# A change to a kernel

A Trainium2 kernel in Tile for eight cores. Each change is traced through the code before it is run; then its result is given, and at the end why.

## The inputs

From the reference program:

~~~python
D_MODEL = 1024
BATCH = 1
SEQ = 1024
DEPTH = 1
DEC_BATCH = 1
DEC_SEQ = 512
PAST_LEN = 128
GRID_W = 64
N_MEM = 256
EPS = 1e-6
POOL_GROUPS = 4
POOL_GROUP_DIM = D_MODEL // 8
POOL_WIDTH = POOL_GROUPS * POOL_GROUP_DIM
POOL_WINDOWS = (2, 4, 8, 16)
N_HEADS = 8
N_KV_HEADS = 2
HEAD_DIM = 64
ATTN_WIDTH = N_HEADS * HEAD_DIM
KV_WIDTH = N_KV_HEADS * HEAD_DIM
AXIS_DIM = HEAD_DIM // 2
ROPE_THETA = 10000.0
Q_BLOCK = 128
N_X_HEADS = 4
X_HEAD_DIM = D_MODEL // 8
X_WIDTH = N_X_HEADS * X_HEAD_DIM
N_BRANCH = 3
BRANCH_WIDTH = 512
IN_WIDTHS = (POOL_WIDTH, POOL_WIDTH, ATTN_WIDTH, KV_WIDTH, KV_WIDTH, ATTN_WIDTH, X_WIDTH, X_WIDTH, N_BRANCH * D_MODEL)
IN_DIM = 2 * POOL_WIDTH + 2 * ATTN_WIDTH + 2 * KV_WIDTH + 2 * X_WIDTH + N_BRANCH * D_MODEL
kernel_name = "hybrid_pool_gqa_xattn_gated_encoder"
_drawn_inputs = setup_float32
def setup_float32(seed: int = 0) -> dict:
    key = jax.random.key(0)
    ks = jax.random.split(key, 20)
    f32 = jnp.float32
    nrm = lambda k, shape, s: (jax.random.normal(k, shape, f32) * s).astype(f32)
    return {
        "x_prompt": nrm(ks[0], (BATCH, SEQ, D_MODEL), 1.0),
        "x_sample": nrm(ks[1], (DEC_BATCH, DEC_SEQ, D_MODEL), 1.0),
        "mem_prompt": nrm(ks[2], (BATCH, N_MEM, D_MODEL), 1.0),
        "mem_sample": nrm(ks[3], (DEC_BATCH, N_MEM, D_MODEL), 1.0),
        "ln_pre": 1.0 + nrm(ks[4], (D_MODEL,), 0.02),
        "ln_post": 1.0 + nrm(ks[5], (D_MODEL,), 0.02),
        "ln_mem": 1.0 + nrm(ks[6], (D_MODEL,), 0.02),
        "w_in": nrm(ks[7], (D_MODEL, IN_DIM), D_MODEL ** -0.5),
        "b_merge": nrm(ks[8], (N_BRANCH, D_MODEL), 0.01),
        "q_norm": 1.0 + nrm(ks[9], (HEAD_DIM,), 0.02),
        "k_norm": 1.0 + nrm(ks[10], (HEAD_DIM,), 0.02),
        "w_pool": nrm(ks[11], (POOL_GROUPS, POOL_GROUP_DIM, POOL_GROUP_DIM), POOL_GROUP_DIM ** -0.5),
        "pool_scale": 1.0 + nrm(ks[12], (POOL_WIDTH,), 0.1),
        "w_mem_kv": nrm(ks[13], (D_MODEL, 2 * X_WIDTH), D_MODEL ** -0.5),
        "w_branch": nrm(ks[14], (N_BRANCH, BRANCH_WIDTH, D_MODEL), BRANCH_WIDTH ** -0.5),
        "w_out": nrm(ks[15], (D_MODEL, D_MODEL), D_MODEL ** -0.5),
    }
def setup_float32(seed=0):
    import zlib
    import numpy as np
    out = dict(_drawn_inputs(seed))
    spreads = {}
    factors = {'ln_pre': 2.683,
     'ln_post': 10.634,
     'ln_mem': 8.0,
     'b_merge': 23.477,
     'q_norm': 8.0,
     'k_norm': 8.0}
    for name, (base, spread) in spreads.items():
        noise = np.random.default_rng([zlib.crc32(name.encode()), seed]).standard_normal(out[name].shape)
        drawn = base * np.exp(spread * noise) if base else spread * noise
        out[name] = __import__('jax').numpy.asarray(drawn.astype(out[name].dtype))
    for name, factor in factors.items():
        out[name] = (out[name] * factor).astype(out[name].dtype)
    return out
def setup_inputs():
    return {k: jnp.asarray(v).astype(jnp.bfloat16) for k, v in setup_float32(0).items()}
~~~

## The kernel

This version passes the check below.

~~~python
import numpy as np
import ml_dtypes
from concourse import bass, mybir
from concourse.libnrt import PhysicalAddress, get_dma_mask_from_physical, logical_to_physical_core_id
from concourse.kernels.custom_comms.operand import DstId, remote_transfer
F32, BF, FH = mybir.dt.float32, mybir.dt.bfloat16, mybir.dt.float16
ACT = mybir.ActivationFunctionType
ALU = mybir.AluOpType
AX = mybir.AxisListType
EPS = 1e-6
P = 128
NTAB = 640
POOL_W = (2, 4, 8, 16)
NB = 11
INFLIGHT = 3
FIRST = 2
def input_shard_spec():
    return {
        "x_prompt": (None, ("core_a", "core_b", "hbm"), None),
        "x_sample": (None, ("core_a", "core_b", "hbm"), None),
        "mem_prompt": (None, "hbm", None),
        "mem_sample": (None, "hbm", None),
    }
def _tables():
    tab = np.zeros((8, P, NTAB), np.float32)
    inv = 10000.0 ** (-np.arange(0, 32, 2, dtype=np.float64) / 32)
    cnt = np.zeros((8, P, 4, 192), np.float32)
    mask = np.ones((8, P, 2), np.float32)
    for r in range(8):
        row = np.concatenate([2 * r + np.arange(128) // 64, np.full(64, r)])
        col = np.concatenate([np.arange(128) % 64, np.arange(64)])
        ang = np.concatenate([row[:, None] * inv, col[:, None] * inv], axis=1)
        d = np.arange(P) % 64
        tab[r, :, 0:192] = np.cos(ang)[:, d // 2].T
        tab[r, :, 192:384] = np.sin(ang)[:, d // 2].T
        dd = np.arange(64)
        sgn = np.where(dd % 2 == 0, -1.0, 1.0)
        c = np.cos(ang)[:, dd // 2]
        s = np.sin(ang)[:, dd // 2] * sgn
        tab[r, :, 384:448] = c[:128]
        tab[r, :, 448:512] = s[:128]
        tab[r, :64, 512:576] = c[128:]
        tab[r, :64, 576:640] = s[128:]
        mask[r, :, 0] = r > 0
        mask[r, :, 1] = r < 7
        for g, w in enumerate(POOL_W):
            for base, n, L, o in ((r * 128, 128, 1024, 0), (r * 64, 64, 512, 128)):
                t = base + np.arange(n)
                lo = np.clip(t - w // 2, 0, L)
                hi = np.clip(t + (w - 1 - w // 2) + 1, 0, L)
                cnt[r, :, g, o:o + n] = 1.0 / (hi - lo)
    return tab.astype(np.float16), np.concatenate([cnt.reshape(8, P, 768), mask], 2).astype(np.float16)
def _consts():
    rot = np.zeros((P, P))
    for i in range(64):
        rot[2 * i + 1, 2 * i] = -1.0
        rot[2 * i, 2 * i + 1] = 1.0
    b = np.zeros((P, 2))
    b[:64, 0] = 1
    b[64:, 1] = 1
    half = np.concatenate([np.eye(P), rot], 1).astype(np.float16)
    bf = np.concatenate([np.eye(P), b], 1).astype(ml_dtypes.bfloat16)
    return np.concatenate([half.view(np.uint16), bf.view(np.uint16)], 1).view(np.float16)
def kernel(tc, ins, outs):
    from contextlib import ExitStack
    with ExitStack() as es:
        _body(tc, tc.nc, ins, outs, es)
def _send_to_zero(tc, tcc, sem, recv, src):
    for arm in tc.SwitchCoreId([mybir.EngineType.Pool], n=512):
        base = arm.logical - arm.logical % 8
        rank = arm.logical % 8
        phys = [logical_to_physical_core_id((base + r) % 128, arm.node_id_4, trn_type="TRN2") for r in range(8)]
        assert phys[rank] == arm.pa.phys
        pa = PhysicalAddress.from_phys(phys[0])
        masks = [get_dma_mask_from_physical(p, phys[0]) for p in phys]
        if rank == 0:
            tcc.wait_entry_barrier(synchronizes=[])
            tcc.wait_inc(sem, sum(bin(m).count("1") for m in masks[1:]), acquire=[recv])
        else:
            tcc.remote_dma(recv[:, rank, :], src, remote_sem=sem, pid=pa.pnc, routing_id=arm.pa.rid, dma_engine_mask=masks[rank])
def _body(tc, nc, ins, outs, es):
    V, S, G_, T, D = nc.vector, nc.scalar, nc.gpsimd, nc.tensor, nc.sync
    tabs, cnts = _tables()
    tab_d = nc.inline_tensor(tabs, name="tab_c")
    cnt_d = nc.inline_tensor(cnts, name="cnt_c")
    c16_d = nc.inline_tensor(_consts(), name="c16_c")
    ps_np = np.concatenate([np.tile(np.eye(64), (2, 2)), np.tile(np.eye(32), (4, 4))], 1).astype(np.float32)
    pair_d = nc.inline_tensor(ps_np, name="pair_c")
    pool = es.enter_context(tc.sbuf_pool(name="sb", bufs=1))
    ring = es.enter_context(tc.sbuf_pool(name="ring", bufs=NB))
    wk = es.enter_context(tc.sbuf_pool(name="wk", bufs=2))
    sm = es.enter_context(tc.sbuf_pool(name="sm", bufs=4))
    pz = es.enter_context(tc.psum_pool(name="pz", bufs=2))
    pS = es.enter_context(tc.psum_pool(name="pS", bufs=2))
    pT = es.enter_context(tc.psum_pool(name="pT", bufs=2))
    x_p, x_s = ins["x_prompt"], ins["x_sample"]
    w_in, w_mem, w_br, w_out = ins["w_in"], ins["w_mem_kv"], ins["w_branch"], ins["w_out"]
    xa = wk.tile([P, 1024], BF, tag="xin", name="xa")
    xb = wk.tile([P, 1024], BF, tag="xin", name="xb")[0:64, :]
    c16 = pool.tile([P, 386], FH, name="c16")
    tab = pool.tile([P, NTAB], FH, name="tab")
    vrow0 = pool.tile([8, P], BF, name="vrow0")
    vrow1 = pool.tile([9, P], BF, name="vrow1")
    vrow2 = pool.tile([28, P], BF, name="vrow2")
    gk = pool.tile([P, 64], BF, name="gk")
    wkv = pool.tile([P, 8, 256], BF, name="wkv")
    cnt = pool.tile([P, 770], FH, name="cnt")
    wp = pool.tile([P, 4, 128], BF, name="wp")
    groups = ((1, 0, 64), (0, 0, 64), (0, 64, 32), (0, 96, 32))
    lnps = {n: pool.tile([P, 8 * n], BF, name=f"lnps{n}") for n in (64, 32)}
    xres = [pool.tile([P, 8 * n], BF, name=f"xres{i}") for i, (_, _, n) in enumerate(groups)]
    pair = pool.tile([P, 2 * P], F32, name="pair")
    def row(ap):
        return ap.rearrange("(o p) -> o p", o=1)
    D.dma_start(out=xa[:], in_=x_p[0, :, :])
    D.dma_start(out=xb, in_=x_s[0, :, :])
    D.dma_start(out=c16[:], in_=c16_d[:, :])
    S.dma_start(out=vrow0[:], in_=ins["ln_pre"].rearrange("(o p) -> o p", p=P))
    S.preload_act_table(ACT.Exp)
    warm = pool.tile([P, 128], BF, name="warm")
    V.memset(warm[:], 0.0)
    wps = pz.tile([P, 128], F32, tag="z", name="wps")
    chunks = {}
    order = []
    def cols(src):
        v = src.rearrange("(k p) c -> p k c", p=P)
        return [(lambda t, h=h: t[:, :, h * 256:(h + 1) * 256], v[:, :, h * 256:(h + 1) * 256]) for h in range(2)]
    def win(c0):
        return cols(w_in[:, c0:c0 + 512])
    def rows(src):
        v = src.rearrange("(g p) c -> p g c", p=P)
        return [(lambda t, h=h: t[:, :, h * 512:(h + 1) * 512], v[:, :, h * 512:(h + 1) * 512]) for h in range(2)]
    state = {"next": 0}
    flow = []
    def paced(ins_):
        if len(flow) >= INFLIGHT:
            tc.add_manual_dep(ins_.ins, flow[-INFLIGHT].ins.name,
                              mybir.DependencyInfo(mybir.DependencyClass.Sync, mybir.DependencyReason.DATA), reason="bounded DMA queue")
        flow.append(ins_)
    def extra_loads(name):
        if name == "xg":
            D.dma_start(out=vrow2[0:24, :], in_=ins["b_merge"].rearrange("n (o p) -> (n o) p", p=P))
            D.dma_start(out=vrow2[24:28, :], in_=ins["pool_scale"].rearrange("(o p) -> o p", p=P))
            D.dma_start(out=cnt[:], in_=cnt_d[bass.ds(pid, 1), :, :].rearrange("o p c -> (o p) c"))
        elif name == "pg":
            D.dma_start(out=wp[:], in_=ins["w_pool"].rearrange("g c d -> c g d"))
        elif name in ("m1", "m2"):
            n = 64 if name == "m1" else 32
            D.dma_start(out=lnps[n][:], in_=ins["ln_post"].rearrange("(b c) -> b c", c=8 * n).unsqueeze(1).to_broadcast([P // n, n, 8 * n]))
        elif name in ("m3", "m4", "m5", "b0"):
            i = ("m3", "m4", "m5", "b0").index(name)
            o, t0, n = groups[i]
            D.dma_start(out=xres[i][:], in_=(x_p, x_s)[o][0, t0:t0 + n, :].rearrange("t (b c) -> b t c", c=8 * n))
        elif name == "b1":
            D.dma_start(out=pair[:], in_=pair_d[:, :])
    def load_mem():
        for t, cond, src in zip(mems, (pid % 4 < 2, pid % 4 > 1), ("mem_prompt", "mem_sample")):
            D.dma_start(out=t[:], in_=ins[src][0, :, :], cond=cond)
    def load_next():
        if state["next"] >= len(order):
            return
        name, srcs, shape = order[state["next"]]
        state["next"] += 1
        t = ring.tile(shape, BF, tag="w", name="w_" + name)
        for sl, src in srcs:
            paced(D.dma_start(out=sl(t), in_=src))
        chunks[name] = t
        extra_loads(name)
    wkv_src = w_in[:, 1536:1792].rearrange("(k p) c -> p k c", p=P)
    paced(D.dma_start(out=wkv[:], in_=wkv_src))
    z_shape, b_shape = [P, 8, 512], [P, 4, 1024]
    wq = chunks["q"] = ring.tile(z_shape, BF, tag="w", name="w_q")
    (sl, src), (sl1, src1) = win(1024)
    paced(D.dma_start(out=sl(wq), in_=src))
    D.dma_start(out=gk[:], in_=row(ins["k_norm"]).to_broadcast([P, 64]))
    pid = D.partition_id()
    ppid = G_.partition_id()
    D.dma_start(out=tab[:, 384:640], in_=tab_d[bass.ds(pid, 1), :, 384:640].rearrange("o p c -> (o p) c"))
    paced(D.dma_start(out=sl1(wq), in_=src1))
    D.dma_start(out=vrow1[8:9, :].rearrange("o (r d) -> o r d", r=2), in_=row(ins["q_norm"]).unsqueeze(1).to_broadcast([1, 2, 64]))
    D.dma_start(out=vrow1[0:8, :], in_=ins["ln_mem"].rearrange("(o p) -> o p", p=P))
    D.dma_start(out=tab[:, 0:384], in_=tab_d[bass.ds(pid, 1), :, 0:384].rearrange("o p c -> (o p) c"))
    order += [("ag", win(1792), z_shape), ("pi", win(0), z_shape)]
    order += [("mem", [(lambda t, h=h: t[:, :, h * 256:(h + 1) * 256],
                        w_mem[:, bass.ds((pid // 4) * 256 + h * 512, 256)].rearrange("(k p) c -> p k c", p=P)) for h in range(2)], z_shape)]
    order += [("xq", win(2304), z_shape), ("xg", win(2816), z_shape), ("pg", win(512), z_shape)]
    order += [(f"m{i}", win(3328 + 512 * i), z_shape) for i in range(6)]
    order += [("b0", rows(w_br[0]), b_shape)]
    order += [("b1", [(lambda t, h=h: t[h * 64:(h + 1) * 64], w_br[1, h * 256:(h + 1) * 256].rearrange("(g d) c -> d g c", d=64)) for h in range(2)], b_shape)]
    order += [("b2", rows(w_br[2]), b_shape)]
    order += [(f"o{i}", cols(w_out[:, 512 * i:512 * i + 512]), z_shape) for i in range(2)]
    load_next()
    ident = c16[:, 0:128]
    rot = c16[:, 128:256]
    identb = c16[:, 256:384].bitcast(BF)
    bones = c16[:, 384:386].bitcast(BF)
    mhalf = pool.tile([P, 16], F32, name="mhalf")
    G_.memset(mhalf[:], -0.5)
    mems = [pool.tile([P, 1024], BF, name=f"mem{i}") for i in range(2)]
    for t in mems:
        V.memset(t[:], 0.0)
    load_mem()
    for _ in range(NB - FIRST):
        load_next()
    with tc.manual_schedule(engines={mybir.EngineType.PE, mybir.EngineType.Activation, mybir.EngineType.DVE}):
        _stages(locals())
def _stages(env):
    (tc, nc, V, S, G_, T, D, ins, outs, pool, ring, wk, sm, pz, pS, pT, chunks, load_next, pid, ppid, mems, wkv, tab, gk, ident, identb,
     bones, mhalf, cnt, vrow0, vrow1, vrow2, wp, groups, lnps, xres, pair, rot, xa, xb, warm, wps) = (env[n] for n in (
        "tc nc V S G_ T D ins outs pool ring wk sm pz pS pT chunks load_next pid ppid mems wkv tab gk ident identb "
        "bones mhalf cnt vrow0 vrow1 vrow2 wp groups lnps xres pair rot xa xb warm wps").split())
    def warmup(n):
        for _ in range(n):
            T.matmul(wps[:], lhsT=warm[:], rhs=warm[:], start=True, stop=True)
    def rms_sum(x, n, nm, act=False):
        junk = wk.tile([P, 2, 512], BF, tag="junk", name="junk")
        ss = sm.tile([P, 2], F32, tag="ss", name="ss_" + nm)
        r = sm.tile([P, 1], F32, tag="rr", name="r_" + nm)
        S.activation(out=junk[0:n, 0, :], in_=x[:, 0:512], func=ACT.Square, scale=1.0 / 32, accum_out=ss[0:n, 0:1])
        if act:
            S.activation(out=junk[0:n, 1, :], in_=x[:, 512:1024], func=ACT.Square, scale=1.0 / 32, accum_out=ss[0:n, 1:2])
        else:
            V.scalar_tensor_tensor(out=junk[0:n, 1, :], in0=x[:, 512:1024], scalar=1.0 / 1024, in1=x[:, 512:1024], op0=ALU.mult, op1=ALU.mult, accum_out=ss[0:n, 1:2])
        return r, ss
    def rms_power(r, ss, n):
        V.scalar_tensor_tensor(out=r[0:n, :], in0=ss[0:n, 0:1], scalar=EPS, in1=ss[0:n, 1:2], op0=ALU.add, op1=ALU.add)
        return G_.tensor_tensor(out=r[0:n, :], in0=r[0:n, :], in1=mhalf[0:n, 0:1], op=ALU.pow)
    def rms_diag(r, n):
        dg = wk.tile([P, 128], FH, tag="dg", name="dg")
        V.tensor_scalar(out=dg[0:n, 0:n], in0=ident[0:n, 0:n], scalar1=r[0:n, 0:1], scalar2=None, op0=ALU.mult)
        return dg
    def turned(x, dg, n, b, ps):
        tp = ps.tile([P, 4, 128], F32, tag="T" if ps is pT else "z", name="xT")
        for k in range(4):
            T.matmul(tp[:, k, 0:n], lhsT=x[0:n, (4 * b + k) * 128:(4 * b + k + 1) * 128], rhs=dg[0:n, 0:n], start=True, stop=True)
        return tp
    def evac_dve(dst, tp, n, vecs, b):
        V.tensor_tensor(out=dst[:, 4 * b:4 * b + 4, :], in0=tp[:, :, 0:n], in1=vecs[:, 4 * b:4 * b + 4].unsqueeze(2).to_broadcast([P, 4, n]), op=ALU.mult)
    def evac_act(dst, tp, n, vecs, b):
        for k in range(4):
            S.activation(out=dst[:, 4 * b + k, :], in_=tp[:, k, 0:n], func=ACT.Copy, scale=vecs[:, 4 * b + k:4 * b + k + 1])
    hT = pool.tile([P, 8, 192], FH, name="hT")
    warmup(36)
    ra, ssa = rms_sum(xa[:], 128, "a")
    rms_power(ra, ssa, 128)
    rb, ssb = rms_sum(xb, 64, "b")
    rms_power(rb, ssb, 64)
    def columns(rows, n, ps):
        vps = ps.tile([P, 16], BF, tag="T" if ps is pT else "z", name="vps")
        T.transpose(vps[:, 0:n], rows[:], identb[0:n, 0:n])
        vec = pool.tile([P, n], F32, name=f"vec{n}")
        V.tensor_copy(out=vec[:], in_=vps[:, 0:n])
        return vec
    lnpre = columns(vrow0, 8, pT)
    warmup(4)
    dga = rms_diag(ra, 128)
    tpa = [turned(xa, dga, 128, b, pT) for b in range(2)]
    dgb = rms_diag(rb, 64)
    evac_dve(hT[:, :, 0:128], tpa[0], 128, lnpre, 0)
    evac_act(hT[:, :, 0:128], tpa[1], 128, lnpre, 1)
    warmup(6)
    tpb = [turned(xb, dgb, 64, b, pz) for b in range(2)]
    for b in range(2):
        evac_dve(hT[:, :, 128:192], tpb[b], 64, lnpre, b)
    send1 = pool.tile([P, 384], FH, name="send1")
    send2 = pool.tile([P, 632], FH, name="send2")
    ga1 = pool.tile([P, 8, 384], FH, name="ga1")
    ga2 = pool.tile([P, 8, 632], FH, name="ga2")
    def gather(dst, src):
        with tc.collective(replica_groups=[list(range(8))], shared_outs=[dst], sems=1) as cc:
            (recv,) = cc.sems
            cc.remote_dma_broadcast_einops(dst, src, remote_sem=recv, repeat="R p f -> S p R f")
            cc.wait_inc(recv, 16, acquire=[dst])
    def z_pair(w, sel, nm, N=192):
        ps = pz.tile([P, 2, N], F32, tag="z", name="z_" + nm)
        for j, c in enumerate(sel):
            for k in range(8):
                halves = c(k)
                m = P // len(halves)
                for i, lh in enumerate(halves):
                    T.matmul(ps[i * m:(i + 1) * m, j, :], lhsT=lh, rhs=hT[:, k, :], start=(k == 0), stop=(k == 7))
        return ps
    def natural(w, i):
        return lambda k: [w[:, k, i * 128:(i + 1) * 128]]
    def headpair(w, g):
        return lambda k: [w[:, k, (kv * 4 + g) * 64:(kv * 4 + g + 1) * 64] for kv in range(2)]
    kvA = pS.tile([P, 512], F32, tag="S", name="kvA")
    for k in range(8):
        T.matmul(kvA[:, 0:256], lhsT=hT[:, k, 0:128], rhs=wkv[:, k, :], start=(k == 0), stop=(k == 7))
    kvB = pS.tile([P, 512], F32, tag="S", name="kvB")
    for k in range(8):
        T.matmul(kvB[0:64, 0:192], lhsT=hT[:, k, 128:192], rhs=wkv[:, k, 0:192], start=(k == 0), stop=(k == 7))
        T.matmul(kvB[64:128, 128:192], lhsT=hT[:, k, 128:192], rhs=wkv[:, k, 192:256], start=(k == 0), stop=(k == 7))
    tabk = pool.tile([P, 4, 64], F32, name="tabk")
    gsw = gk[:].rearrange("p (i two) -> p i two", two=2)
    for j in range(4):
        src = tab[:, 384 + 64 * j:448 + 64 * j]
        if j % 2 == 0:
            G_.tensor_tensor(out=tabk[:, j, :], in0=src, in1=gk[:], op=ALU.mult)
        else:
            for e in range(2):
                G_.tensor_tensor(out=tabk[:, j, :].rearrange("p (i two) -> p i two", two=2)[:, :, e],
                                 in0=src.rearrange("p (i two) -> p i two", two=2)[:, :, e], in1=gsw[:, :, 1 - e], op=ALU.mult)
    kset = []
    for i, (ps, n, v0) in enumerate(((kvA, 128, 192), (kvB, 64, 320))):
        kc = wk.tile([P, 2, 64], F32, tag="kn", name="kc")
        V.tensor_copy(out=kc[0:n], in_=ps[0:n, 0:128].rearrange("p (h d) -> p h d", h=2))
        rk = wk.tile([P, 2], F32, tag="rk", name="rk")
        for h in range(2):
            junk = wk.tile([P, 64], BF, tag="junk64", name="junk64")
            S.activation(out=junk[0:n, :], in_=kc[0:n, h, :], func=ACT.Square, accum_out=rk[0:n, h:h + 1])
        vn = (128, 64)[i]
        S.activation(out=send1[:, v0:v0 + vn], in_=ps[:, 128:128 + vn], func=ACT.Copy)
        t1 = wk.tile([P, 2, 64], F32, tag="kt1", name="kt1")
        t2 = wk.tile([P, 2, 64], F32, tag="kt2", name="kt2")
        V.tensor_tensor(out=t1[0:n], in0=kc[0:n], in1=tabk[0:n, 2 * i, :].unsqueeze(1).to_broadcast([n, 2, 64]), op=ALU.mult)
        kv_ = kc[0:n].rearrange("p h (i two) -> p h i two", two=2)
        t2v = t2[0:n].rearrange("p h (i two) -> p h i two", two=2)
        s2v = tabk[0:n, 2 * i + 1, :].rearrange("p (i two) -> p i two", two=2)
        V.tensor_tensor(out=t2v[:, :, :, 0], in0=kv_[:, :, :, 1], in1=s2v[:, :, 0].unsqueeze(1).to_broadcast([n, 2, 32]), op=ALU.mult)
        V.tensor_scalar(out=rk[0:n, :], in0=rk[0:n, :], scalar1=1.0 / 64, scalar2=EPS, op0=ALU.mult, op1=ALU.add)
        G_.tensor_tensor(out=rk[0:n, :], in0=rk[0:n, :], in1=mhalf[0:n, 0:2], op=ALU.pow)
        V.tensor_tensor(out=t2v[:, :, :, 1], in0=kv_[:, :, :, 0], in1=s2v[:, :, 1].unsqueeze(1).to_broadcast([n, 2, 32]), op=ALU.mult)
        V.tensor_tensor(out=t1[0:n], in0=t1[0:n], in1=t2[0:n], op=ALU.add)
        kset.append((t1, rk, n))
    cosT, sinT = tab[:, 0:192], tab[:, 192:384]
    seg = ((0, 128), (128, 64))
    qT = [pool.tile([P, 4, n], FH, name=f"qT{n}") for _, n in seg]
    sq = [pool.tile([P, 4, n], BF, name=f"sq{n}") for _, n in seg]
    w = chunks["q"]
    qps, qrs, qt1s = [], [], []
    for gp in range(2):
        ps = z_pair(w, [headpair(w, 2 * gp), headpair(w, 2 * gp + 1)], "q")
        for (o, n), d in zip(seg, sq):
            S.activation(out=d[:, 2 * gp:2 * gp + 2, :], in_=ps[:, :, o:o + n], func=ACT.Square)
        qr = wk.tile([P, 2, 192], FH, tag="qr", name="qr")
        S.activation(out=qr[:], in_=ps[:], func=ACT.Copy)
        qps.append(ps)
        qrs.append(qr)
        if gp == 0:
            vec = columns(vrow1, 9, pT)
            lnmem, gq = vec[:, 0:8], vec[:, 8:9]
            rotg = pool.tile([P, P], FH, name="rotg")
            V.tensor_scalar(out=rotg[:], in0=rot, scalar1=gq, scalar2=None, op0=ALU.mult)
    load_next()
    def q_cos(gp):
        t1 = wk.tile([P, 2, 192], F32, tag="qt1", name="qt1")
        V.scalar_tensor_tensor(out=t1[:], in0=qps[gp][:], scalar=gq, in1=cosT.unsqueeze(1).to_broadcast([P, 2, 192]), op0=ALU.mult, op1=ALU.mult)
        qt1s.append(t1)
    def q_rot(gp):
        rp = pT.tile([P, 2, 192], F32, tag="T", name="rp")
        T.matmul(rp[:].rearrange("p a t -> p (a t)"), lhsT=rotg[:], rhs=qrs[gp][:].rearrange("p a t -> p (a t)"), start=True, stop=True)
        t2 = wk.tile([P, 2, 192], F32, tag="qt2", name="qt2")
        V.tensor_tensor(out=t2[:], in0=rp[:], in1=sinT.unsqueeze(1).to_broadcast([P, 2, 192]), op=ALU.mult)
        for (o, n), d in zip(seg, qT):
            G_.tensor_tensor(out=d[:, 2 * gp:2 * gp + 2, :], in0=qt1s[gp][:, :, o:o + n], in1=t2[:, :, o:o + n], op=ALU.add)
    krs = []
    for t1, rk, n in kset:
        kr = wk.tile([P, 128], FH, tag="kr", name="kr")
        for h in range(2):
            V.tensor_scalar(out=kr[0:n, h * 64:h * 64 + 64], in0=t1[0:n, h, :], scalar1=rk[0:n, h:h + 1], scalar2=None, op0=ALU.mult)
        krs.append(kr)
    q_cos(0)
    for i, (kr, n, col0) in enumerate(((krs[0], 128, 0), (krs[1], 64, 128))):
        kp = pT.tile([P, 128], FH, tag="T", name="kp")
        T.transpose(kp[:, 0:n], kr[0:n, :], ident[0:n, 0:n])
        V.tensor_copy(out=send1[:, col0:col0 + n], in_=kp[:, 0:n])
    gather(ga1[:], send1[:])
    q_cos(1)
    V.tensor_tensor(out=mems[0][:], in0=mems[0][:], in1=mems[1][:], op=ALU.add)
    def gate_half(name, sel, gt, gp):
        w = chunks[name]
        ps = z_pair(w, [sel(w, 2 * gp), sel(w, 2 * gp + 1)], name)
        th = wk.tile([P, 2, 192], F32, tag="th", name="th")
        S.activation(out=th[:], in_=ps[:], func=ACT.Tanh, scale=0.5)
        if gp == 1:
            load_next()
        return lambda: V.scalar_tensor_tensor(out=gt[:, 2 * gp:2 * gp + 2, :], in0=th[:], scalar=1.0, in1=ps[:], op0=ALU.add, op1=ALU.mult)
    g1 = pool.tile([P, 4, 192], BF, name="gate_ag")
    stt0 = gate_half("ag", headpair, g1, 0)
    q_rot(0)
    q_rot(1)
    rm, ssm = rms_sum(mems[0][:], 128, "m", act=True)
    stt0()
    rqp = pS.tile([P, 16], F32, tag="S", name="rqp")
    for g in range(4):
        T.matmul(rqp[:, 2 * g:2 * g + 2], lhsT=sq[0][:, g, :], rhs=bones, start=True, stop=True)
    for gp in range(2):
        T.matmul(rqp[:, 8 + 2 * gp:10 + 2 * gp], lhsT=sq[1][:, 2 * gp:2 * gp + 2, :].rearrange("p g t -> p (g t)"), rhs=bones, start=True, stop=True)
    rq = pool.tile([P, 12], F32, name="rq")
    V.tensor_scalar(out=rq[:], in0=rqp[:, 0:12], scalar1=1.0, scalar2=64 * EPS, op0=ALU.mult, op1=ALU.add)
    mpow = rms_power(rm, ssm, 128)
    for c in range(3):
        rp_ = G_.tensor_tensor(out=rq[:, 4 * c:4 * c + 4], in0=rq[:, 4 * c:4 * c + 4], in1=mhalf[:, 0:4], op=ALU.pow)
        tc.add_manual_dep(rp_.ins, mpow.ins.name, mybir.DependencyInfo(mybir.DependencyClass.NoSync, mybir.DependencyReason.DATA), reason="memory norm first")
    gate_half("ag", headpair, g1, 1)()
    dgm = rms_diag(rm, 128)
    memT = pool.tile([P, 8, 128], FH, name="memT")
    U = pool.tile([P, 4, 222], F32, name="U")
    mixed = pool.tile([P, 4, 192], BF, name="mixed")
    w = chunks["pi"]
    edge = send2[:, 512:632].rearrange("p (g t) -> p g t", g=4)
    for gp in range(2):
        gs = slice(2 * gp, 2 * gp + 2)
        ps = z_pair(w, [natural(w, 2 * gp), natural(w, 2 * gp + 1)], "pi")
        S.activation(out=U[:, gs, 8:136], in_=ps[:, :, 0:128], func=ACT.Copy)
        S.activation(out=U[:, gs, 151:215], in_=ps[:, :, 128:192], func=ACT.Copy)
        for c, b, n in ((0, 8, 7), (7, 128, 8), (15, 151, 7), (22, 207, 8)):
            G_.tensor_copy(out=edge[:, gs, c:c + n], in_=U[:, gs, b:b + n])
        if gp == 0:
            tpm = [turned(mems[0], dgm, 128, h, pT) for h in range(2)]
            evac_dve(memT[:], tpm[0], 128, lnmem, 0)
            evac_act(memT[:], tpm[1], 128, lnmem, 1)
    load_next()
    def mem_k():
        mkp = pz.tile([P, 2, 128], F32, tag="z", name="mkp")
        wm = chunks["mem"]
        for h in range(2):
            for k in range(8):
                T.matmul(mkp[:, h, :], lhsT=wm[:, k, h * 128:(h + 1) * 128], rhs=memT[:, k, :], start=(k == 0), stop=(k == 7))
        S.activation(out=send2[:, 0:256], in_=mkp[:].rearrange("p h t -> p (h t)"), func=ACT.Copy)
        return nothing
    def mem_v():
        mvp = pz.tile([P, 256], F32, tag="z", name="mvp")
        wm = chunks["mem"]
        for k in range(8):
            T.matmul(mvp[:], lhsT=memT[:, k, :], rhs=wm[:, k, 256:512], start=(k == 0), stop=(k == 7))
        V.tensor_copy(out=send2[:, 256:512], in_=mvp[:])
        load_next()
        gather(ga2[:], send2[:])
        pool_mix()
        return nothing
    br = [pool.tile([P, 4, 192], BF, name=f"br{n}") for n in range(3)]
    bhalf = pool.tile([P, 24], F32, name="bhalf")
    pscale = pool.tile([P, 4], F32, name="pscale")
    def merge_vectors():
        v2ps = pT.tile([P, 28], BF, tag="T", name="v2ps")
        T.transpose(v2ps[:], vrow2[:], identb[0:28, 0:28])
        V.tensor_scalar(out=bhalf[:], in0=v2ps[:, 0:24], scalar1=0.5, scalar2=None, op0=ALU.mult)
        V.tensor_copy(out=pscale[:], in_=v2ps[:, 24:28])
    def pool_mix():
        left, right = (ppid + 7) % 8, (ppid + 1) % 8
        for o, n, c, slot, m in ((0, 8, 7, left, 0), (136, 7, 0, right, 1), (143, 8, 22, left, 0), (215, 7, 15, right, 1)):
            hv = ga2[:, bass.ds(slot, 1), 512:632].rearrange("p o (g t) -> p (o g) t", g=4)
            G_.tensor_tensor(out=U[:, :, o:o + n], in0=hv[:, :, c:c + n], in1=cnt[:, 768 + m:769 + m].unsqueeze(2).to_broadcast([P, 4, n]), op=ALU.mult)
        cur = U
        for g, wd in enumerate(POOL_W):
            sh = wd // 2
            nxt = wk.tile([P, 888], F32, tag="dbl", name=f"dbl{g}")[:, 0:(4 - g) * 222].rearrange("p (g t) -> p g t", t=222)
            ln = 222 - (wd - 1)
            lo = 0 if g == 0 else 1
            G_.tensor_tensor(out=nxt[:, :, 0:ln], in0=cur[:, lo:, 0:ln], in1=cur[:, lo:, sh:sh + ln], op=ALU.add)
            for base, n, o in ((8, 128, 0), (151, 64, 128)):
                pl = wk.tile([P, 128], F32, tag="pl", name="pl")
                G_.tensor_tensor(out=pl[:, 0:n], in0=nxt[:, 0, base - sh:base - sh + n], in1=cnt[:, g * 192 + o:g * 192 + o + n], op=ALU.mult)
                G_.tensor_tensor(out=mixed[:, g, o:o + n], in0=pl[:, 0:n], in1=U[:, g, base:base + n], op=ALU.subtract)
            cur = nxt
    hsl = [slice(kv * 64, (kv + 1) * 64) for kv in range(2)]
    XS = 128 ** -0.5
    class Part:
        def __init__(self, sp, nseg, seglen, scales, act):
            self.sp, self.nseg, self.len, self.scales, self.act = sp, nseg, seglen, scales, act
        def top(self):
            n = self.nseg
            nmax = sm.tile([P, 4], F32, tag="nmax", name="nmax")
            V.tensor_reduce(out=nmax[:, 0:n], in_=self.sp, axis=AX.X, op=ALU.max, negate=True)
            self.bias = sm.tile([P, 4], F32, tag="bias", name="bias")
            if isinstance(self.scales, float):
                V.tensor_scalar(out=self.bias[:, 0:n], in0=nmax[:, 0:n], scalar1=self.scales, scalar2=None, op0=ALU.mult)
            else:
                V.tensor_tensor(out=self.bias[:, 0:n], in0=nmax[:, 0:n], in1=self.scales, op=ALU.mult)
        def exp(self):
            self.p = wk.tile([P, self.nseg, self.len], FH, tag="p", name="p")
            self.l = sm.tile([P, 4], F32, tag="l", name="l")
            for i in range(self.nseg):
                S.activation(out=self.p[:, i, :], in_=self.sp[:, i, :], func=ACT.Exp, bias=self.bias[:, i:i + 1],
                             scale=self.scales if isinstance(self.scales, float) else self.scales[:, i:i + 1], accum_out=self.l[:, i:i + 1])
        def norm(self):
            n = self.nseg
            V.reciprocal(out=self.l[:, 0:n], in_=self.l[:, 0:n])
            for i in range(n):
                V.tensor_scalar(out=self.p[:, i, :], in0=self.p[:, i, :], scalar1=self.l[:, i:i + 1], scalar2=None, op0=ALU.mult)
        def turn(self, shape, moves):
            self.tp = pT.tile([P] + shape, FH, tag="T", name="tp")
            for dst, src in moves(self.tp, self.p):
                T.transpose(dst, src, ident)
            self.pt = wk.tile([P] + shape, FH, tag="pt", name="pt")
        def evac(self):
            if self.act:
                S.activation(out=self.pt[:], in_=self.tp[:], func=ACT.Copy)
            else:
                V.tensor_copy(out=self.pt[:], in_=self.tp[:])
    class Prompt:
        def __init__(self, g):
            self.g = g
        def scores(self):
            g = self.g
            sps = [pS.tile([P, 1, 1024], F32, tag="S", name="sp") for _ in range(2)]
            for hf in range(2):
                for kv in range(2):
                    T.matmul(sps[kv][:, 0, hf * 512:(hf + 1) * 512], lhsT=qT[0][hsl[kv], g, :], rhs=ga1[hsl[kv], 4 * hf:4 * hf + 4, 0:128], start=True, stop=True)
            self.parts = [Part(sps[kv][:], 1, 1024, rq[:, 2 * g + kv:2 * g + kv + 1], kv == 1) for kv in range(2)]
        def turn(self, i):
            self.parts[i].turn([8, 128], lambda tp, p: [(tp[:, r, :], p[:, 0, r * 128:(r + 1) * 128]) for r in range(8)])
        def values(self):
            self.o = pT.tile([P, 128], F32, tag="T", name="oacc")
            for r in range(8):
                for kv in range(2):
                    T.matmul(self.o[hsl[kv], :], lhsT=ga1[:, r, 192 + kv * 64:256 + kv * 64], rhs=self.parts[kv].pt[:, r, :], start=(r == 0), stop=(r == 7))
        def gated(self):
            V.tensor_tensor(out=br[1][:, self.g, 0:128], in0=self.o[:], in1=g1[:, self.g, 0:128], op=ALU.mult)
    class Sample:
        def __init__(self, gp):
            self.gp = gp
        def scores(self):
            gp = self.gp
            sp = pS.tile([P, 2, 512], F32, tag="S", name="sps")
            for kv in range(2):
                T.matmul(sp[:, kv, :], lhsT=qT[1][hsl[kv], 2 * gp:2 * gp + 2, :].rearrange("p g t -> p (g t)"), rhs=ga1[hsl[kv], :, 128:192], start=True, stop=True)
            self.parts = [Part(sp[:], 2, 512, rq[:, 8 + 2 * gp:10 + 2 * gp], False)]
        def turn(self, i):
            self.parts[0].turn([8, 128], lambda tp, p: [(tp[hsl[kv], r, :], p[:, kv, r * 64:(r + 1) * 64]) for r in range(8) for kv in range(2)])
        def values(self):
            self.o = pS.tile([P, 2, 512], F32, tag="S", name="oas")
            for r in range(8):
                for kv in range(2):
                    T.matmul(self.o[hsl[kv], kv, 0:128], lhsT=ga1[hsl[kv], r, 320:384], rhs=self.parts[0].pt[hsl[kv], r, :], start=(r == 0), stop=(r == 7))
        def gated(self):
            gs = slice(2 * self.gp, 2 * self.gp + 2)
            for kv in range(2):
                V.tensor_tensor(out=br[1][hsl[kv], gs, 128:192], in0=self.o[hsl[kv], kv, 0:128].rearrange("p (a t) -> p a t", a=2), in1=g1[hsl[kv], gs, 128:192], op=ALU.mult)
    class CrossPrompt:
        def scores(self):
            sp = pS.tile([P, 4, 256], F32, tag="S", name="xsp")
            for h in range(4):
                f, hh = h // 2, h % 2
                T.matmul(sp[:, h, :], lhsT=xqT[:, h, 0:128], rhs=ga2[:, 4 * f:4 * f + 2, hh * 128:(hh + 1) * 128], start=True, stop=True)
            self.parts = [Part(sp[:], 4, 256, XS, True)]
        def turn(self, i):
            self.parts[0].turn([8, 128], lambda tp, p: [(tp[:, 2 * h + m, :], p[:, h, m * 128:(m + 1) * 128]) for h in range(4) for m in range(2)])
        def values(self):
            self.o = pT.tile([P, 4, 128], F32, tag="T", name="oax")
            for h in range(4):
                f, hh = h // 2, h % 2
                for m in range(2):
                    T.matmul(self.o[:, h, :], lhsT=ga2[:, 4 * f + m, 256 + hh * 128:384 + hh * 128], rhs=self.parts[0].pt[:, 2 * h + m, :], start=(m == 0), stop=(m == 1))
        def gated(self):
            V.tensor_tensor(out=br[2][:, :, 0:128], in0=self.o[:], in1=g2[:, :, 0:128], op=ALU.mult)
    class CrossSample:
        def scores(self):
            sp = pS.tile([P, 2, 256], F32, tag="S", name="xss")
            for f in range(2):
                for hh in range(2):
                    T.matmul(sp[hsl[hh], f, :], lhsT=xqT[:, 2 * f + hh, 128:192], rhs=ga2[:, 4 * f + 2:4 * f + 4, hh * 128:(hh + 1) * 128], start=True, stop=True)
            self.parts = [Part(sp[:], 2, 256, XS, False)]
        def turn(self, i):
            self.parts[0].turn([2, 2, 128], lambda tp, p: [(tp[:, f, m, :], p[:, f, m * 128:(m + 1) * 128]) for f in range(2) for m in range(2)])
        def values(self):
            self.o = pT.tile([P, 4, 64], F32, tag="T", name="oaxs")
            for f in range(2):
                for hh in range(2):
                    for m in range(2):
                        T.matmul(self.o[:, 2 * f + hh, :], lhsT=ga2[:, 4 * f + 2 + m, 256 + hh * 128:384 + hh * 128],
                                 rhs=self.parts[0].pt[:, f, m, hh * 64:(hh + 1) * 64], start=(m == 0), stop=(m == 1))
        def gated(self):
            V.tensor_tensor(out=br[2][:, :, 128:192], in0=self.o[:], in1=g2[:, :, 128:192], op=ALU.mult)
    g0 = pool.tile([P, 4, 192], BF, name="gate_pg")
    g2 = pool.tile([P, 4, 192], BF, name="gate_xg")
    xqT = pool.tile([P, 4, 192], FH, name="xqT")
    tm = pool.tile([P, 24, 192], FH, name="tm")
    def nothing():
        pass
    def xq_half(gp):
        w = chunks["xq"]
        ps = z_pair(w, [natural(w, 2 * gp), natural(w, 2 * gp + 1)], "xq")
        S.activation(out=xqT[:, 2 * gp:2 * gp + 2, :], in_=ps[:], func=ACT.Copy)
        if gp == 1:
            load_next()
        return nothing
    def merge_half(i, gp):
        w = chunks[f"m{i}"]
        ps = z_pair(w, [natural(w, 2 * gp), natural(w, 2 * gp + 1)], "m")
        for j in range(2):
            f = 4 * i + 2 * gp + j
            S.activation(out=tm[:, f, :], in_=ps[:, j, :], func=ACT.Tanh, bias=bhalf[:, f:f + 1], scale=0.5)
        if gp == 1:
            load_next()
        return nothing
    def pool_half(gp):
        ps = pT.tile([P, 2, 192], F32, tag="T", name="z_wp")
        for j in range(2):
            T.matmul(ps[:, j, :], lhsT=wp[:, 2 * gp + j, :], rhs=mixed[:, 2 * gp + j, :], start=True, stop=True)
        for j in range(2):
            g = 2 * gp + j
            V.scalar_tensor_tensor(out=br[0][:, g, :], in0=ps[:, j, :], scalar=pscale[:, g:g + 1], in1=g0[:, g, :], op0=ALU.mult, op1=ALU.mult)
    accs, mTs = {}, {}
    def branch(i, t0, n, parts=1, between=None, pool_product=False, defer=False, pending=()):
        ts = slice(t0, t0 + 64)
        w = chunks[f"b{n}"]
        no = 8 // parts
        if n == 0:
            accs[i] = wk.tile([P, 8, 64], BF, tag="acc", name="acc")
        elif n == 2:
            mTs[i] = pool.tile([P, 8, 64], BF, name=f"mT{i}")
        acc = accs[i]
        sums = []
        for h in range(parts):
            if h == 0:
                ps = pz.tile([P, no, 64], F32, tag="z", name="z_b")
            else:
                ps = pS.tile([P, no, 64], F32, tag="S", name="z_b")
            os = slice(h * no, (h + 1) * no)
            for o in range(no):
                if between and o == 6:
                    between()
                for k in range(4):
                    T.matmul(ps[:, o, :], lhsT=w[:, k, (h * no + o) * 128:(h * no + o + 1) * 128], rhs=br[n][:, k, ts], start=(k == 0), stop=(k == 3))
            gate = tm[:, n * 8 + h * no:n * 8 + (h + 1) * no, ts]
            dst = acc[:, os] if n == 0 else wk.tile([P, no, 64], BF, tag="gb" if n == 2 else "pt", name="gb")[:]
            if pool_product:
                S.activation(out=dst, in_=ps[:], func=ACT.Copy)
                up = wk.tile([P, no, 64], BF, tag="p", name="up")
                G_.tensor_scalar(out=up[:], in0=gate, scalar1=1.0, scalar2=None, op0=ALU.add)
                G_.tensor_tensor(out=dst, in0=up[:], in1=dst, op=ALU.mult)
            else:
                V.scalar_tensor_tensor(out=dst, in0=gate, scalar=1.0, in1=ps[:], op0=ALU.add, op1=ALU.mult)
            for f in pending:
                f()
            pending = ()
            if n > 0:
                total = lambda os=os, dst=dst: V.tensor_tensor(out=(acc if n == 1 else mTs[i])[:, os], in0=acc[:, os], in1=dst, op=ALU.add)
                if defer:
                    sums.append(total)
                else:
                    total()
        return sums
    units = [Prompt(g) for g in range(4)] + [Sample(0), Sample(1), CrossPrompt(), CrossSample()]
    halves = [lambda h=h: xq_half(h) for h in range(2)]
    halves += [lambda h=h: gate_half("xg", natural, g2, h) for h in range(2)]
    halves += [lambda h=h: gate_half("pg", natural, g0, h) for h in range(2)]
    halves += [lambda i=i, h=h: merge_half(i, h) for i in range(6) for h in range(2)]
    first, second, rest = [], [], halves[:]
    for a, b in ((0, 2), (1, 1), (1, 1), (2, 1), (2, 1), (2, 1), (1, 1), (1, 0)):
        first.append([rest.pop(0) for _ in range(a)])
        second.append([rest.pop(0) for _ in range(b)])
    first[0] = [mem_k, mem_v]
    second[7] = [lambda: branch(0, 128, 0)]
    prev = None
    for step, u in enumerate(units):
        u.scores()
        for part in u.parts:
            part.top()
        if step == 0:
            first[0].pop(0)()
            u.parts[0].exp()
            first[0].pop(0)()
        else:
            u.parts[0].exp()
            first[step].pop(0)()()
        u.parts[0].norm()
        if len(u.parts) > 1:
            u.parts[1].exp()
        post = first[step][0]() if first[step] else nothing
        if prev is not None:
            prev.values()
            prev.gated()
        if len(u.parts) > 1:
            u.parts[1].norm()
        post()
        posts = [z() for z in second[step]]
        if step == 2:
            merge_vectors()
        if step in (4, 5):
            pool_half(step - 4)
        for i, part in enumerate(u.parts):
            u.turn(i)
            part.evac()
        for post in posts:
            if post:
                post()
        prev = u
    assert not rest
    recv = [ring.tile([P, 8, 512], BF, tag="w", name=f"recv{i}")[:] for i in range(2)]
    last = ring.tile([P, 2, 8, 256], BF, tag="w", name="recv2")
    recv += [last[:, 0], last[:, 1]]
    class Output:
        def __init__(self, i):
            self.i = i
            self.o, self.t0, self.n = groups[i]
            self.c = 8 * self.n
        def project(self, ks):
            n, c = self.n, self.c
            if ks[0] == 0:
                self.ps = pS.tile([P, 512], F32, tag="S", name="psY")[:, 0:c]
            off = self.t0 % 64
            for k in ks:
                for b in range(P // n):
                    w = chunks[f"o{b * c // 512}"]
                    T.matmul(self.ps[b * n:(b + 1) * n, :], lhsT=mTs[min(self.i, 2)][:, k, off:off + n], rhs=w[:, k, b * c % 512:b * c % 512 + c], start=(k == 0), stop=(k == 7))
        def squares(self):
            self.ss = sm.tile([P, 1], F32, tag="fss", name="fss")
            junk = wk.tile([P, 2, 512], BF, tag="junk", name="junkf")
            S.activation(out=junk[:, 0, 0:self.c], in_=self.ps, func=ACT.Square, accum_out=self.ss[:])
        def scale(self):
            self.t = wk.tile([P, 888], F32, tag="dbl", name="ft")[:, 0:self.c]
            V.tensor_tensor(out=self.t, in0=self.ps, in1=lnps[self.n][:], op=ALU.mult)
        def total(self):
            pp = pT.tile([P, 1], F32, tag="T", name="pp")
            T.matmul(pp[:], lhsT=pair[:, (0 if self.n == 64 else P):][:, 0:P], rhs=self.ss[:], start=True, stop=True)
            self.r = sm.tile([P, 1], F32, tag="fr", name="fr")
            S.activation(out=self.r[:], in_=pp[:], func=ACT.Sqrt, scale=1.0 / 1024, bias=eps[:])
        def send(self):
            i = self.i
            y = recv[i][:, 0, :]
            V.reciprocal(out=self.r[:], in_=self.r[:])
            V.scalar_tensor_tensor(out=y, in0=self.t, scalar=self.r[:, 0:1], in1=xres[i][:], op0=ALU.mult, op1=ALU.add)
            _send_to_zero(tc, cc, cc.sems[i], recv[i], y)
        def store(self, eng, p, blocks=None):
            per = (128, 64)[self.o]
            v = outs[self.o][0].rearrange("(r t) (b c) -> b t r c", t=per, c=self.c)[:, self.t0:self.t0 + self.n]
            for b in blocks or range(P // self.n):
                eng.dma_start(out=v[b], in_=recv[self.i][b * self.n:(b + 1) * self.n], cond=(p == 0))
    ALL = list(range(8))
    eps = sm.tile([P, 1], F32, tag="feps", name="eps")
    G_.memset(eps[:], 16 * EPS)
    S.preload_act_table(ACT.Sqrt)
    spid = S.partition_id()
    with tc.collective(replica_groups=[list(range(8))], shared_outs=[recv[0], recv[1], last[:]], sems=4, stream="out") as cc:
        out = [Output(i) for i in range(4)]
        branch(1, 0, 0)
        units[-1].values()
        units[-1].gated()
        branch(0, 128, 1)
        branch(0, 128, 2)
        branch(1, 0, 1)
        branch(1, 0, 2)
        out[0].project(ALL)
        out[0].squares()
        out[0].scale()
        out[1].project(ALL[:4])
        out[0].total()
        out[1].project(ALL[4:])
        out[0].send()
        out[0].store(D, pid)
        out[1].squares()
        out[1].scale()
        branch(2, 64, 0, between=out[1].total, pool_product=True)
        out[1].send()
        out[1].store(D, pid)
        sums = branch(2, 64, 1, defer=True)
        branch(2, 64, 2, 2, pending=sums)
        out[2].project(ALL)
        out[2].squares()
        out[2].scale()
        out[3].project(ALL[:5])
        out[2].total()
        out[3].project(ALL[5:])
        out[2].send()
        out[3].squares()
        out[3].total()
        out[3].scale()
        out[3].send()
        out[2].store(S, spid)
        out[3].store(D, pid)
~~~

## The check

Each version is built for the chip and then run in the instruction-level simulator with its race detector on. The run must end, and the outputs must be finite and agree with the reference within bounds. A version can fail by a data race, a semaphore race, a deadlock, NaN or inf, wrong values, a read of memory that it has not written, or a refusal by the build. The simulator fills memory that was never written with NaN and refuses most reads of bytes that still belong to an earlier tile. Tile gives a tile its slot at its first write; tiles of one tag take their slots in the order in which the code first writes them, while other ready work may be reordered; a deadlock over slots is found when the kernel is built.

## Change 1, to the kernel above

~~~diff
--- before.py
+++ after.py
@@ -120,7 +120,7 @@
     warm = pool.tile([P, 128], BF, name="warm")
     V.memset(warm[:], 0.0)
     wps = pz.tile([P, 128], F32, tag="z", name="wps")
-    chunks = {}
+    chunks, last_dma = {}, {}
     order = []
     def cols(src):
         v = src.rearrange("(k p) c -> p k c", p=P)
@@ -165,6 +165,7 @@
         for sl, src in srcs:
             paced(D.dma_start(out=sl(t), in_=src))
         chunks[name] = t
+        last_dma[name] = flow[-1]
         extra_loads(name)
     wkv_src = w_in[:, 1536:1792].rearrange("(k p) c -> p k c", p=P)
     paced(D.dma_start(out=wkv[:], in_=wkv_src))
@@ -205,9 +206,9 @@
     with tc.manual_schedule(engines={mybir.EngineType.PE, mybir.EngineType.Activation, mybir.EngineType.DVE}):
         _stages(locals())
 def _stages(env):
-    (tc, nc, V, S, G_, T, D, ins, outs, pool, ring, wk, sm, pz, pS, pT, chunks, load_next, pid, ppid, mems, wkv, tab, gk, ident, identb,
+    (tc, nc, V, S, G_, T, D, ins, outs, pool, ring, wk, sm, pz, pS, pT, chunks, load_next, pid, ppid, mems, last_dma, wkv, tab, gk, ident, identb,
      bones, mhalf, cnt, vrow0, vrow1, vrow2, wp, groups, lnps, xres, pair, rot, xa, xb, warm, wps) = (env[n] for n in (
-        "tc nc V S G_ T D ins outs pool ring wk sm pz pS pT chunks load_next pid ppid mems wkv tab gk ident identb "
+        "tc nc V S G_ T D ins outs pool ring wk sm pz pS pT chunks load_next pid ppid mems last_dma wkv tab gk ident identb "
         "bones mhalf cnt vrow0 vrow1 vrow2 wp groups lnps xres pair rot xa xb warm wps").split())
     def warmup(n):
         for _ in range(n):
@@ -406,12 +407,14 @@
         S.activation(out=U[:, gs, 8:136], in_=ps[:, :, 0:128], func=ACT.Copy)
         S.activation(out=U[:, gs, 151:215], in_=ps[:, :, 128:192], func=ACT.Copy)
         for c, b, n in ((0, 8, 7), (7, 128, 8), (15, 151, 7), (22, 207, 8)):
-            G_.tensor_copy(out=edge[:, gs, c:c + n], in_=U[:, gs, b:b + n])
+            copied = G_.tensor_copy(out=edge[:, gs, c:c + n], in_=U[:, gs, b:b + n])
         if gp == 0:
             tpm = [turned(mems[0], dgm, 128, h, pT) for h in range(2)]
             evac_dve(memT[:], tpm[0], 128, lnmem, 0)
             evac_act(memT[:], tpm[1], 128, lnmem, 1)
     load_next()
+    tc.add_manual_dep(copied.ins, last_dma["xg"].ins.name,
+                      mybir.DependencyInfo(mybir.DependencyClass.Sync, mybir.DependencyReason.DATA), reason="weights first")
     def mem_k():
         mkp = pz.tile([P, 2, 128], F32, tag="z", name="mkp")
         wm = chunks["mem"]
@@ -640,7 +643,7 @@
     halves += [lambda h=h: gate_half("pg", natural, g0, h) for h in range(2)]
     halves += [lambda i=i, h=h: merge_half(i, h) for i in range(6) for h in range(2)]
     first, second, rest = [], [], halves[:]
-    for a, b in ((0, 2), (1, 1), (1, 1), (2, 1), (2, 1), (2, 1), (1, 1), (1, 0)):
+    for a, b in ((0, 2), (2, 1), (2, 1), (2, 1), (1, 1), (1, 1), (1, 1), (1, 0)):
         first.append([rest.pop(0) for _ in range(a)])
         second.append([rest.pop(0) for _ in range(b)])
     first[0] = [mem_k, mem_v]
~~~

### Trace

1. The diff, hunk by hunk.
 - `chunks, last_dma = {}, {}`: a second Python dictionary, no device memory.
 - `last_dma[name] = flow[-1]` in `load_next`: keeps the handle of the last paced DMA of each ring chunk (tag "w", 11 slots).
 - `_stages`: `last_dma` added to the unpacked tuple and to the name string.
 - Edge copies: the result of `G_.tensor_copy` is kept as `copied`, and after `load_next()` a Sync edge is added between `copied` and `last_dma["xg"]`. It touches `send2`, `U`, the ring chunk w_xg and a DMA semaphore wait on Pool.
 - The pairs `(a, b)` that deal `halves` into `first` and `second` change. This moves projections in time, so it touches `chunks`, the pz tag "z", `th`, `tm`, `bhalf`, `g0` and `g2`.

2. Names. The tuple now reads `ppid, mems, last_dma, wkv, tab`, and the string reads `ppid mems last_dma wkv tab`. The positions agree. `last_dma` is a local of `_body`, so `locals()` holds it. In `load_next`, `flow[-1]` is read after the `for sl, src in srcs` loop, which appends at least once through `paced`. For "xg" the source is `win(2816)`, two halves, so the handle is the second half. This closes.

3. Is `last_dma["xg"]` set before it is read? `order` starts ag, pi, mem, xq, xg, pg, m0, m1, m2, m3. One `load_next()` in `_body` takes ag, and `for _ in range(NB - FIRST)` runs 9 times, taking pi through m3. So xg is loaded before `_stages` begins. The key exists.

4. Could the new edge close a cycle? `paced` calls `add_manual_dep(ins_.ins, flow[-INFLIGHT].ins.name, ...)`, where the newer DMA waits for the older. The first argument therefore waits for the second, and `copied` waits for the xg DMA. Ring slots used by then: q is 1, ag is 2, pi 3, mem 4, xq 5, xg 6. Eleven slots exist, so xg waits for no release. Its pacing edges lead back through xq, mem, pi, ag, q and wkv. Ahead of it on the SP queue also stand the `mems` loads, whose only compute predecessors are `V.memset(t[:], 0.0)`. Nothing there depends on `copied`, on `U` or on `send2`. No cycle.

5. Does the edge damage anything on Pool? `copied` is the last copy of gp = 1, `edge[:, 2:4, 22:30]` from `U[:, 2:4, 207:215]`, both SBUF. The wait only delays it and later Pool work. The Trainium skill's page on DMA states that the full completion count means that the data has landed, and a dependency on the whole DMA uses that. `gather(ga2[:], send2[:])` follows `copied` through `send2`. Only time changes here.

6. The counts. `halves` has 2 xq + 2 xg + 2 pg + 12 merge = 18. New sums: a = 0+2+2+2+1+1+1+1 = 10, b = 2+1+1+1+1+1+1+0 = 8. Total 18, so `assert not rest` holds. Every `first[step]` for step 1 to 7 has at least one entry for `pop(0)`. `first[0]` is replaced with `[mem_k, mem_v]` and had a = 0; `second[7]` is replaced and had b = 0. Nothing is lost.

7. The deal by hand, new version:
 - step 0: second xq0, xq1.
 - step 1: first xg0, xg1; second pg0.
 - step 2: first pg1, m0 half 0; second m0 half 1.
 - step 3: first m1 half 0, m1 half 1; second m2 half 0.
 - step 4: first m2 half 1; second m3 half 0.
 - step 7: first m5 half 1; second the branch.
 The old deal had step 2 as first pg0, second pg1, and the first merge half at step 3.

8. Step 1 under the new deal. `first[step].pop(0)()()` runs xg0 with its product. Then `post = first[step][0]()` runs xg1 and keeps its product until `post()`. `prev.values()` and `prev.gated()` come between; `Prompt.values` takes a "T" tile, not a "z" tile. `post()` reads xg1's `ps` and `th` before pg0 is issued in `second[1]`. With two "z" slots and two `th` slots nothing is overtaken. The reads of `g2` come later, the first at the gated call of CrossPrompt in step 7. This closes.

9. Step 2 under the new deal: does m0 have what it reads? `merge_half(0, 0)` runs as `post = first[step][0]()`. It issues `S.activation(out=tm[:, f, :], in_=ps[:, j, :], func=ACT.Tanh, bias=bhalf[:, f:f + 1], scale=0.5)` for f = 0 and 1. `w = chunks["m0"]` was loaded as the seventh of the initial ten loads, so the weights are in order.

10. Who writes `bhalf`? The tile is made by `bhalf = pool.tile([P, 24], F32, name="bhalf")`. The only write is in `merge_vectors`: `V.tensor_scalar(out=bhalf[:], in0=v2ps[:, 0:24], scalar1=0.5, ...)`. That function is called once, in `if step == 2: merge_vectors()`. In the loop body that line stands after `posts = [z() for z in second[step]]`, and so after both `post = first[step][0]()` and the list comprehension.

11. So in program order at step 2: pg1; m0 half 0, reading `bhalf[:, 0:1]` and `bhalf[:, 1:2]`; m0 half 1 in `second[2]`, reading columns 2 and 3; only then the write of `bhalf`. Could the scheduler put the write first? Tile takes its dependencies from the access order, so a read recorded before a write gives a write-after-read edge, which holds the write back. Activation and DVE are also under `tc.manual_schedule`. No other path fills `bhalf`, and its pool has one buffer with no earlier writer of that name.

12. Effect. Four ACTIVATEs take their per-partition bias from bytes never written under this tile. The tile has not even had a first write to give it a slot. If the read reaches the simulator it meets NaN fill or another tile's bytes; tanh of that would go to `tm[:, 0:4, :]` and on through `branch(…, 0)`. The read itself comes before any output.

13. Remaining places. `pool_half` at steps 4 and 5 needs `g0` and `pscale`: pg1 is at step 2 and `merge_vectors` ends step 2, so both are ready. Merge halves from step 3 on read a written `bhalf`. `load_next` calls keep the consumption order xq, xg, pg, m0 and so on, so ring slots free in the old order.

14. Weighing. The Pool edge closes, because xg needs no slot release. The only fault is the read of `bhalf` two projections before `merge_vectors`, certain on every schedule. The forecast is a read of never-written memory; NaN in an output would be the later sign of the same fault.

Verdict before the run: it reads memory that it has not written, or goes out of bounds (chance of passing: 3 in 100).

### Result

The version read memory that it had not written, or went out of bounds.

~~~text
concourse.bass_interp.WorkerFailure: Worker process crashed during simulation: 1 (exit code 1), 2 (exit code 1), 3 (exit code 1), 4 (exit code 1), 5 (exit code 1), 6 (exit code 1), 7 (exit code 1), 8 (exit code 1)
Worker 1 raised RuntimeError: Attempt to read data for sbuf tensor bhalf_657 (id: 97) accessed memory that's uninitialized
(The other workers' errors are in this exception's `raised`, and on stderr.)
~~~

## Trying a fix

Steps 10 and 11 of the trace found this fault. The message's `bhalf_657` is the tile made by `bhalf = pool.tile([P, 24], F32, name="bhalf")`, read unwritten on worker 1. The new `(a, b)` deal needs `merge_vectors()` before the first merge half, in step 2; the end of step 1 precedes every merge half.

~~~diff
--- before.py
+++ after.py
@@ -672,5 +672,5 @@
         post()
         posts = [z() for z in second[step]]
-        if step == 2:
+        if step == 1:
             merge_vectors()
         if step in (4, 5):
~~~

`vrow2` is loaded right after chunk xg, among the initial ten loads, so step 1 can transpose it. There `v2ps` falls between `oacc` and the two `tp` tiles of tag "T", as it did in step 2, and holds no "z" slot beside pg0. No tile is added, so space is unchanged. The deal sums to 18 and the Pool edge closes. The remaining risk is a fault in later steps that the early stop hid. Chance of passing: 91 in 100.

The patched version passed the check.

The run confirms that moving `merge_vectors()` to the end of step 1 cures the read, with the new pairs and the Pool edge both kept; no later fault showed. It adds no data dependency beyond the true one on `bhalf`, but its transpose now stands one step earlier in the TensorE order. The run does not test the Pool edge alone, and the patched version was not run on a chip.

## Why change 1 failed

A read traced before the write of its tile gets no wait on that write, since Tile takes its dependencies from the order of accesses in the code. Before the change the old pairs protected these lines: m0 began at step 3, after `merge_vectors()`.

A chip would be harmed too: by the Trainium skill's ScalarE page, ACTIVATE computes `func(scale * in + bias)`, so leftover bytes would shift the merge gates in `tm[:, 0:4, :]` (not run).

The trace in hindsight. The forecast was right. Step 10 decided it, by finding the sole writer of the bias tile and its place after both calls; step 11 drew the order. Step 4's "Nothing there depends on `copied`, on `U` or on `send2`. No cycle." holds: no load printed ahead of xg depends on any of them. Step 6's sums recount to 10 + 8 = 18, and step 7's deal is right for the steps that it lists (it leaves out steps 5 and 6). Step 14's "two projections before" holds: both m0 halves precede `merge_vectors()`. The patched version passes with the Pool edge and the new pairs in place, so those closures are supported in the simulator.

To carry over. When a change deals projections to earlier steps of an unrolled schedule, find for each moved projection the writes of every side operand that it reads, such as a bias vector, and check that they are still traced first.
